# A change to a kernel

A Trainium2 kernel in raw Bass. Each change is traced through the code before it is run; then its result is given, and at the end why.

## The inputs

From the reference program:

~~~python
D_MODEL = 1024
BATCH = 1
SEQ = 256
DEPTH = 2
GRID_W = 64
CTX_LEN = 256
N_MIXERS = 4
BLOCK = 128
WINDOW = 128
WIN_HEADS = 16
WIN_KV = 4
WIN_HD = 64
AX_HEADS = 8
AX_KV = 2
AX_HD = 128
ML_HEADS = 4
ML_DK = 128
ML_DV = 256
ML_CHUNK = 128
D_FF = 2816
ROPE_THETA = 10000.0
EPS = 1e-6
NEG = -1e30
DEPTH_2 = 1
HEAD_DIM = 64
N_NSA_HEADS = 8
N_NSA_KV = 2
NSA_GROUP = N_NSA_HEADS // N_NSA_KV
N_FOX_HEADS = 8
D_NSA = N_NSA_HEADS * HEAD_DIM
D_FOX = N_FOX_HEADS * HEAD_DIM
D_MIX = D_NSA + D_FOX
D_KV = N_NSA_KV * HEAD_DIM
D_PROJ = D_NSA + 6 * D_KV + 3 * N_NSA_HEADS + 3 * D_FOX + N_FOX_HEADS
CMP_BLOCK = 32
CMP_STRIDE = 16
CMP_HIDDEN = 128
SEL_BLOCK = 64
SEL_TOPK = 16
WINDOW_2 = 512
Q_BLOCK = 128
N_EXPERTS = 32
TOP_K = 4
D_FF_2 = D_MODEL
SWIGLU_LIMIT = 7.0
SWIGLU_ALPHA = 1.702
PLE_DIM = 256
NEG_2 = -1e30
FORCED_SCORE = 1e9
_drawn_inputs = setup_inputs
def setup_inputs(seed=0):
    out = dict(first_inputs(seed))
    for name, value in second_inputs(seed + 1).items():
        if name != "x":
            out[name + "_2"] = value
    return out
def setup_inputs(seed=0):
    import zlib
    import numpy as np
    out = dict(_drawn_inputs(seed))
    spreads = {}
    factors = {'win_q_norm': 4.206,
     'win_k_norm': 3.993,
     'win_sink': 8.0,
     'pe_cmp_k_2': 3.532,
     'b_router_2': 3.022,
     'b_up_2': 8.0,
     'b_down_2': 8.0,
     'ln_ple_2': 150.082,
     'ln_f_2': 22.85}
    for name, (base, spread) in spreads.items():
        noise = np.random.default_rng([zlib.crc32(name.encode()), seed]).standard_normal(out[name].shape)
        drawn = base * np.exp(spread * noise) if base else spread * noise
        out[name] = jnp.asarray(drawn.astype(out[name].dtype))
    for name, factor in factors.items():
        out[name] = (out[name] * factor).astype(out[name].dtype)
    return out
~~~

## The kernel

This version passes the check below. Parts that the changes do not touch are left out, as marked.

~~~python
from contextlib import ExitStack
import numpy as np
import concourse.bass as bass
from concourse import mybir
F32 = mybir.dt.float32
F32R = mybir.dt.float32r
I32 = mybir.dt.int32
ALU = mybir.AluOpType
ACT = mybir.ActivationFunctionType
AX_X = mybir.AxisListType.X
P = 128
D = 1024
KC = D // P
T = 256
TT = 2 * T
# ... lines 16 to 34 left out
CELL = 2048
CELLS = 6
HALVES = 12
MCELLS = HALVES
# ... lines 39 to 42 left out
for _name, _w in [("cond", 16), ("norm_mix", 16), ("norm_ffn", 16), ("ada_b", 96), ("conv", 264), ("sc_conv", 24),
# ... lines 44 to 51 left out
for _name, _w in [("ident", 128), ("mean", 128), ("head_mean", 128), ("rot", 128), ("before", 128), ("tri", 128),
                  ("ones", 128), ("slot", 128), ("pair", 32), ("band", 1024), ("cos", 256), ("sin", 256)]:
# ... lines 54 to 59 left out
    TAB2[_name] = (_n, _w)
    _n += _w
NTAB2 = _n
DENSE = dict(ada=(1, 48), qkv=(1, 6), win_out=(1, 4), up0=(2, 11), down0=(1, 11), sc_in=(1, 12), sc_out=(1, 4),
             up1=(2, 11), down1=(1, 11), w_in=(1, 11), cmp=(1, 2), w_out=(1, 4), w_ple=(1, 1), gate=(1, 4))
# ... lines 65 to 75 stand in the diff
    for name, (times, items) in DENSE.items():
        plan[name] = dict(times=times, items=items, first=[], source=source, split=split)
        source += times * items
        if name in SPLIT_STAGES:
            split += times * items
    plan["moe"] = dict(first=[])
    for name, base, items in RUNS:
        times = plan[name].get("times", 1)
        if name in ("moe", "w_ple"):
            at = 0
        where = [(at + k) % CELLS for k in range(items)]
        for k, c in enumerate(where):
            same = [x for x in range(items) if where[x] == c]
            n = same.index(k)
            plan[name]["first"].append(dict(cell=c, landed=16 * (loads[c] + n + 1), more=16 * len(same),
                                            before=(name, base + k - CELLS, 0) if n else last[c],
                                            again=(name, base + k - CELLS, 0) if n else (name, base + same[-1], -1)))
        for k, c in enumerate(where):
            loads[c] += times if name != "moe" else 0
            last[c] = (name, base + k, times - 1)
        at = (at + items) % CELLS
    return plan, source
SPLIT_STAGES = ("qkv", "up0", "sc_in", "up1", "w_in", "w_out", "gate")
PLAN, DENSE_ITEMS = plan_weights()
ROUTE_EXP = 5
ROUTE_CHOSEN = 9
H_UPDATES = dict(win_out=8, down0=16, sc_out=24, down1=32, w_out=40, moe=48, ple=56)
NORMS = [dict(T=TT, shift=True, ready=None), dict(T=T, shift=True, ready=H_UPDATES["win_out"]),
         dict(T=T, shift=True, ready=H_UPDATES["down0"]), dict(T=T, shift=True, ready=H_UPDATES["sc_out"]),
         dict(T=T, shift=False, ready=H_UPDATES["down1"], gain="ln1"),
         dict(T=T, shift=False, ready=None, gain="gn", groups=2),
         dict(T=T, shift=False, ready=H_UPDATES["w_out"], gain="ln2"),
# ... lines 108 to 119 left out
def build(nc, wdense, wmoe, small_d, tab_d, tab2_d, x_d, ctx_d, p_d, wg_d, wr_d, bup_d, bdown_d, out_d):
    with ExitStack() as stack:
# ... lines 122 to 125 left out
        ring = sb("ring", [P, MCELLS * CELL])
        ring_at = nc.sbuf_base - MCELLS * CELL * 4
        hT = sb("hT", [P, KC, TT])
        aT_ = sb("aT", [P, KC * TT])
        aT_at = nc.sbuf_base - KC * TT * 4
        A = sb("A", [P, 11264])
        A_at = nc.sbuf_base - 11264 * 4
        W = sb("W", [P, 3072])
        sq = sb("sq", [P, 2, TT])
        rstd = sb("rstd", [P, TT])
# ... lines 136 to 146 left out
        ps = stack.enter_context(nc.psum_tensor("ps", [P, 8, 512], F32))
        def vec(name, a=0, b=None):
            o, w = SMALL[name]
            return small[:, o + a:o + (w if b is None else b)]
# ... lines 151 to 153 left out
        ident = table("ident")
        aT = aT_[:].rearrange("p (c t) -> p c t", c=KC)
        aL = aT_[:, 0:KC * T].rearrange("p (c t) -> p c t", c=KC)
        landed = [sem(f"weights_landed{c}") for c in range(CELLS)]
        consts_in = sem("consts_in")
        h_in = sem("h_in")
        conds_ready = sem("conds_ready")
        ada_out, ada_copied, ada_turned = sem("ada_out"), sem("ada_copied"), sem("ada_turned")
        mod_ready = sem("mod_ready")
# ... lines 163 to 167 left out
        wd_hi = placed("wd_hi", ring_at + 4 * CELLS * CELL, 2 * CELL)[:].rearrange("p (b k n) -> p b k n", b=2, k=KC)
        wd_lo = placed("wd_lo", ring_at + 4 * (CELLS + 2) * CELL, 2 * CELL)[:].rearrange("p (b k n) -> p b k n", b=2, k=KC)
        aT_hi = placed("aT_hi", aT_at, KC * TT)[:].rearrange("p (c t) -> p c t", c=KC)
        aT_lo = placed("aT_lo", ring_at + 4 * (CELLS + 4) * CELL, KC * TT)[:].rearrange("p (c t) -> p c t", c=KC)
        aL_hi = placed("aL_hi", ring_at + 4 * (CELLS + 4) * CELL, KC * T)[:].rearrange("p (c t) -> p c t", c=KC)
        aL_lo = placed("aL_lo", ring_at + 4 * (CELLS + 5) * CELL, KC * T)[:].rearrange("p (c t) -> p c t", c=KC)
        split_hi, split_lo = sem("split_hi"), sem("split_lo")
        def cell(c):
            return ring[:, c * CELL:(c + 1) * CELL].rearrange("p (k n) -> p k n", k=KC)
        def has_landed(e, name, k, i=0):
            x = PLAN[name]["first"][k]
            e.wait_ge(landed[x["cell"]], i * x["more"] + x["landed"])
            return cell(x["cell"])
        def split_count(name, k, i=0):
            return PLAN[name]["split"] + i * PLAN[name]["items"] + k + 1
        def may_split(e, name, k, i=0):
            if k >= 2:
                e.wait_ge(*used(name, k - 2, i))
            elif not isinstance(i, int):
                e.wait_ge(*used(name, PLAN[name]["items"] - 1, i - 1))
            elif name != SPLIT_STAGES[0]:
                last = SPLIT_STAGES[SPLIT_STAGES.index(name) - 1]
                e.wait_ge(*used(last, PLAN[last]["items"] - 1, PLAN[last]["times"] - 1))
        def modulated(g):
            return 3 + 2 * (g + 1) + sum(v % 6 in (1, 4) for v in range(g + 1))
# ... lines 193 to 201 stand in the diff
        vall = A[:, 7168:8192].rearrange("p (t d) -> p t d", t=4)
        winPT = [A[:, 8192 + 1024 * b:9216 + 1024 * b].rearrange("p (k q) -> p k q", k=4) for b in range(2)]
        winL = [x.rearrange("p (h s k) -> p h s k", h=2, s=2) for x in (W[:, 0:2048], A[:, 2048:4096])]
        rope_tmp = A[:, 8192:8704].rearrange("p (b t) -> p b t", b=2)
        rt = A[:, 9216:10240].rearrange("p (b t) -> p b t", b=2)
        ff = A[:, 0:FC * TT]
        qk_proj, qk_sq, qk_ss, qk_root = sem("qk_proj"), sem("qk_sq"), sem("qk_ss"), sem("qk_root")
        qk_inv, qk_scaled, qk_rot, qk_rope = sem("qk_inv"), sem("qk_scaled"), sem("qk_rot"), sem("qk_rope")
        qk_width = lambda t: TT if t < 2 else T
        qk_bank = lambda t: ps[:, (0, 1, 5)[t % 3], 0:qk_width(t)]
        v_proj, v_ready, kd_ready = sem("v_proj"), sem("v_ready"), sem("kd_ready")
        att_s, att_l, att_nm = sem("att_s"), sem("att_l"), sem("att_nm")
        att_e, att_inv, att_p, att_t = sem("att_e"), sem("att_inv"), sem("att_p"), sem("att_t")
        att_pt, att_o, att_out = sem("att_pt"), sem("att_o"), sem("att_out")
        wo_out = sem("wo_out")
        ffs = [{k: sem(f"ffn{L}_{k}") for k in ("up", "center", "shift", "silu", "act", "fed", "down")} for L in range(2)]
# ... lines 218 to 224 stand in the diff
        def sc_buf(kind, b):
# ... lines 226 to 232 stand in the diff
                return dict(win_out=wo_out, sc_in=sc_proj, sc_out=sc_out)[name], 2 * k + 2
            if name in ("up0", "up1"):
                return ffs[int(name[-1])]["up"], i * 22 + 2 * k + 2
            if name in ("down0", "down1"):
                S = ffs[int(name[-1])]
                return (S["fed"], k + 1) if k < 10 else (S["down"], KC)
            if name == "w_in":
                return (tm_proj, {2: 1, 9: 2, 10: 3}[k]) if k in (2, 9, 10) else \
                    (in_proj, 2 * (k + 1) if k < 2 else 2 * k)
            if name == "cmp":
                return cmp_proj, k + 1
            if name == "w_out":
# ... lines 245 to 247 left out
            if name == "gate":
# ... lines 249 to 267 left out
        st_rows = [hT[:, :, T:TT], A[:, 8512:8512 + KC * T].rearrange("p (c t) -> p c t", c=KC)]
        L2 = W[:, 0:2048].rearrange("p (b s k) -> p b s k", b=4, s=2)
        PT2 = W[:, 2048:3072].rearrange("p (b k) -> p b k", b=2)
# ... lines 271 to 281 left out
        def up_cells(k):
            return ring[:, k * CELL:(k + 2) * CELL].rearrange("p (q k h n) -> p k h q n", q=2, k=4, h=2)
        def down_cells(k):
            return ring[:, k * CELL:(k + 2) * CELL].rearrange("p (h k n) -> p k h n", h=2, k=4)
# ... lines 286 to 311 left out
        b_up = W[:, 0:16 * PASSES]
        b_down = W[0:NE, 2048:3072]
        b_raw = W[0:2 * NE, 1024:2048]
# ... lines 315 to 331 left out
        moe = {k: sem("moe_" + k) for k in MOE_SEMS}
# ... lines 333 to 361 left out
        def _(sp):
            def load(name, k, i, replaced):
                p = PLAN[name]
                c = p["first"][k]["cell"]
                if replaced is not None:
                    sp.wait_ge(*free(*replaced))
                sp.dma_start(ring[:, c * CELL:(c + 1) * CELL], wdense[p["source"] + k + i * p["items"]]).then_inc(landed[c], 16)
            def stream(name):
                p = PLAN[name]
                for k in range(p["items"]):
                    load(name, k, 0, p["first"][k]["before"])
                if p["times"] > 1:
                    with sp.Fori(1, p["times"]) as i:
                        for k in range(p["items"]):
                            _, item, ago = p["first"][k]["again"]
# ... lines 377 to 387 stand in the diff
            sp.wait_ge(ffs[1]["down"], KC)
            sp.dma_start(tab2[:], tab2_d).then_inc(tab2_in, 16)
            stream("cmp")
            stream("w_out")
            sp.wait_ge(b_o, 32)
# ... lines 393 to 396 left out
            sp.dma_start(hT[:, 0:2, T:TT], p_d).then_inc(p_in, 16)
            def load_cell(k, e):
                sp.dma_start(ring[:, k * CELL:(k + 1) * CELL], wmoe[ORDER[k] + e * MCELLS]).then_inc(moe_landed[k], 16)
            def expert_weights():
                for k in range(MCELLS):
                    if k < CELLS:
                        sp.wait_ge(*free(*PLAN["moe"]["first"][k]["before"]))
                    elif k == CELLS:
# ... lines 405 to 426 left out
            stream("w_ple")
            stream("gate")
# ... lines 429 to 432 left out
        def _(pool):
            def dup_keys():
                for t in range(2):
                    pool.wait_ge(qk_rope, 3 * (t + 1))
                    for g in range(2 * t, 2 * t + 2):
                        for half in range(2):
                            pool.tensor_copy(kd[64 * half:64 * half + 64, g * TT:(g + 1) * TT],
# ... lines 440 to 473 left out
            stage2()
        @block.scalar
        def _(act):
            def consts():
                act.dma_start(small[:], small_d).then_inc(consts_in, 16)
# ... lines 479 to 487 stand in the diff
                act.activation(unread[:, column:column + 1], table("ones", 0, 1), function)
            def round_item(name, k, i=0):
                w = has_landed(act, name, k, i)
                may_split(act, name, k, i)
                act.activation(wd_hi[:, k % 2], w, ACT.Copy).then_inc(split_hi, 1)
            def first_items():
                for g in range(FIRST_GROUPS):
                    ada_copy(g)
                for k in range(2):
                    round_item("qkv", k)
            def norm(n, src=None, before=lambda: None):
# ... lines 499 to 501 left out
                for c in range(KC):
                    if x["ready"]:
                        act.wait_ge(h_updated, x["ready"] - (0 if n == 8 else (KC - 1 - c)))
                    if c >= 2:
                        act.wait_ge(norm_sum, 8 * n + c - 1)
# ... lines 507 to 512 stand in the diff
                    for c in range(KC):
                        for s in range(Tn // T):
                            act.wait_ge(norm_scaled, x["scaled0"] + c * (Tn // T) + s + 1)
                            cols = slice(s * T, (s + 1) * T)
                            shift = dict(bias=mod[:, 48 * layer + 24 * which + c, s:s + 1]) if x["shift"] else {}
                            act.activation((aT_hi if Tn == TT else aL_hi)[:, c, cols], sq[:, c % 2, cols] if Tn == TT else aL[:, c, :],
                                           ACT.Identity if x["shift"] else ACT.Copy, **shift).then_inc(norm_hi, 1)
            def window_qkv():
# ... lines 521 to 525 left out
                for t in range(10):
# ... lines 527 to 532 left out
                    if t in (1, 2, 3, 5):
                        round_item("qkv", {1: 2, 2: 3, 3: 4, 5: 5}[t])
# ... lines 535 to 538 left out
                    if t in QKV_GROUPS:
                        ada_copy(QKV_GROUPS[t])
                root(9)
            def win_attention():
                def exps(c):
                    for b in range(2):
# ... lines 545 to 550 left out
                        act.activation(st[:, 12 + 2 * b:14 + 2 * b], st[:, 4 + 2 * b:6 + 2 * b], ACT.Exp,
                                       bias=vec("sink", 2 * c + b, 2 * c + b + 1)).then_inc(att_e, 1)
# ... lines 553 to 563 left out
                for c in range(10):
# ... lines 565 to 570 left out
                    if c - 1 in ATT_GROUPS:
                        ada_copy(ATT_GROUPS[c - 1])
            def ffn(L, Tn):
                S = ffs[L]
                bring_in(ACT.Silu, L)
                with act.Fori(0, 2) as i:
                    for j in range(11):
# ... lines 578 to 584 left out
                        act.activation(ffn_buf(2, b, Tn), ffn_buf(0, b, Tn), ACT.Silu).then_inc(S["silu"], 1)
# ... lines 586 to 590 left out
            def short_conv():
                for n in range(KC):
                    b = n % 2
                    for k in sc_due(n):
                        round_item("sc_in", k)
# ... lines 596 to 600 left out
                    act.activation(sc_buf(2, b), sc_buf(1, b), ACT.Copy, scale=vec("sc_conv", 8 + n, 9 + n)).then_inc(sc_center, 1)
            def block2_in():
                for f in range(16):
                    for k in w_in_due(f):
                        round_item("w_in", k)
# ... lines 606 to 620 left out
                round_item("w_in", 10)
# ... lines 622 to 701 left out
            def ple():
                for n in range(KC):
                    if n in (2, 4):
                        round_item("gate", n // 2 + 1)
# ... lines 706 to 708 left out
                    act.activation(sq[:, n % 2, 0:T], ps[:, n % 4, T:TT], ACT.Sigmoid).then_inc(ple_sig, 1)
            consts()
            act.wait_ge(h_in, 32)
            act.wait_ge(mod_ready, 1)
# ... lines 713 to 715 left out
            for k in range(2):
                round_item("up0", k)
            norm(1)
            ffn(0, T)
            for k in range(2):
                round_item("sc_in", k)
            norm(2)
            short_conv()
            for k in range(2):
                round_item("up1", k)
            norm(3)
            ffn(1, T)
            for k in range(2):
                round_item("w_in", k)
# ... lines 730 to 734 left out
            for k in range(2):
                round_item("w_out", k)
            act.wait_ge(b_out, 8)
            norm(5, oT2)
            for k in range(2, 4):
                round_item("w_out", k)
# ... lines 741 to 745 left out
            for k in range(2):
                round_item("gate", k)
# ... lines 748 to 750 left out
        @block.vector
        def _(dve):
            def constants():
                dve.memset(conds, 0.0).then_inc(conds_ready, 1)
# ... lines 755 to 762 stand in the diff
                    n = 8 * g + 4 * a
                    dve.tensor_tensor(mod[:, n:n + 4, :], ps[:, 7, 0:16].rearrange("p (b a s) -> p a b s", b=4, a=2)[:, a],
                                      vec("ada_b", n, n + 4).unsqueeze(2).broadcast_to([P, 4, 2]), ALU.add).then_inc(mod_ready, 1)
                if g % 6 in (1, 4):
                    layer, which = g // 6, g % 6 // 4
                    gain = vec(("norm_mix", "norm_ffn")[which], 8 * layer, 8 * layer + 8)
                    dve.wait_ge(mod_ready, modulated(g) - 1)
                    dve.scalar_tensor_tensor(out=ag[:, 2 * layer + which], in0=mod[:, 8 * g:8 * g + 8, :], scalar=1.0,
                                             in1=gain.unsqueeze(2).broadcast_to([P, 8, 2]),
                                             op0=ALU.add, op1=ALU.mult).then_inc(mod_ready, 1)
            def split_item(name, k, i=0):
                dve.wait_ge(split_hi, split_count(name, k, i))
                dve.tensor_tensor(wd_lo[:, k % 2], cell(PLAN[name]["first"][k]["cell"]), wd_hi[:, k % 2].bitcast(F32),
                                  ALU.subtract).then_inc(split_lo, 1)
            def invert(n):
                cols = slice(0, NORMS[n]["T"] * NORMS[n]["groups"])
                dve.wait_ge(norm_root, n + 1)
                dve.reciprocal(rstd[:, cols], rstd[:, cols]).then_inc(norm_inv, 1)
            def norm(n, src=None):
# ... lines 782 to 784 left out
                def scaled(c, s):
                    return sq[:, c % 2, s * T:(s + 1) * T] if Tn == TT else aL[:, c, :]
                def scale(c, s):
                    gain = ag[:, n, c, s:s + 1] if n < 4 else vec(x["gain"], c, c + 1)
                    r = c * G // KC if G > 1 else s
                    if Tn == TT and c >= 2:
# ... lines 791 to 794 left out
                def split(c, s):
                    hi, lo = ((aT_hi, aT_lo) if Tn == TT else (aL_hi, aL_lo))
                    hi, lo = hi[:, c, s * T:(s + 1) * T].bitcast(F32), lo[:, c, s * T:(s + 1) * T]
                    dve.wait_ge(norm_hi, x["split0"] + c * S + s + 1)
                    if x["shift"]:
                        dve.scalar_tensor_tensor(out=lo, in0=scaled(c, s), scalar=mod[:, 48 * (n // 2) + 24 * (n % 2) + c, s:s + 1], in1=hi,
# ... lines 801 to 807 stand in the diff
                        if c < KC:
                            scale(c, s)
                    for s in range(S):
                        if c >= 1 and x["split"]:
                            split(c - 1, s)
            def window_qkv():
                def rope(t):
# ... lines 815 to 822 left out
                    dve.tensor_tensor(dst, dst, rope_tmp[:, b, :], ALU.add).then_inc(qk_rope, 1)
                for t in range(10):
                    b = t % 2
                    if t in (1, 2, 4, 6):
                        split_item("qkv", {1: 2, 2: 3, 4: 4, 6: 5}[t])
# ... lines 828 to 830 left out
                    dst, gain = (kn[:, t, :], vec("k_gain")) if t < 2 else (qall[:, t - 2, :], qg[:])
# ... lines 832 to 835 left out
                    if t - 1 in QKV_GROUPS:
                        modulation(QKV_GROUPS[t - 1])
                rope(9)
            def win_attention():
                def scores(c):
# ... lines 841 to 844 left out
                    for b in range(2):
                        dve.memset(st[:, 30:31], 0.0)
                        for s in range(2):
                            dve.tensor_tensor_reduce(winL[c % 2][:, b, s, :], ps[:, 2 * b + s, :], table("band", s * TT, (s + 1) * TT), 1.0, -3e38,
                                                     ALU.add, ALU.max, st[:, 2 * b + s:2 * b + s + 1]).then_inc(att_l, 1)
                        dve.wait_ge(att_l, 4 * c + 2 * b + 2)
                        dve.tensor_scalar(st[:, 4 + 2 * b:6 + 2 * b], st[:, 2 * b:2 * b + 2], vec("sink", 2 * c + b, 2 * c + b + 1), -1.0,
                                          ALU.max, ALU.mult).then_inc(att_nm, 1)
                def sums(c):
                    st = stats[:, 32 * (c % 2):32 * (c % 2) + 32]
                    dve.wait_ge(att_e, 6 * c + 6)
                    dve.tensor_tensor(st[:, 16:20], st[:, 8:12], st[:, 12:16], ALU.add).then_inc(att_inv, 1)
# ... lines 857 to 863 left out
                for c in range(9):
# ... lines 865 to 868 left out
                    if c - 2 in ATT_GROUPS:
                        modulation(ATT_GROUPS[c - 2])
            def residual(signal, Tn, gate):
                for n in range(KC):
                    dve.wait_ge(signal, n + 1)
                    for s in range(Tn // T):
                        dst = hT[:, n, s * T:(s + 1) * T]
                        y = ps[:, n, s * T:(s + 1) * T]
                        dve.scalar_tensor_tensor(out=dst, in0=y, scalar=mod[:, gate + n, s:s + 1], in1=dst,
                                                 op0=ALU.mult, op1=ALU.add).then_inc(h_updated, 1)
            def ffn(L, Tn, after):
                S = ffs[L]
                with dve.Fori(0, 2) as i:
                    for j in range(11):
                        jj, b = i * 11 + j, j % 2
                        for s in range(2):
# ... lines 885 to 887 left out
                            dve.scalar_tensor_tensor(out=c[:, :, 1:T], in0=y[:, :, 0:T - 1],
                                                     scalar=conv(L, 0, s)[:, bass.ds(jj, 1)], in1=c[:, :, 1:T],
                                                     op0=ALU.mult, op1=ALU.add).then_inc(S["shift"], 1)
                            dve.wait_ge(S["shift"], jj * 4 + 2 * s + 1)
                            dve.scalar_tensor_tensor(out=c[:, :, 0:T - 1], in0=y[:, :, 1:T],
                                                     scalar=conv(L, 2, s)[:, bass.ds(jj, 1)], in1=c[:, :, 0:T - 1],
                                                     op0=ALU.mult, op1=ALU.add).then_inc(S["shift"], 1)
                        if j + 2 < 11:
                            split_item(f"up{L}", j + 2, i)
                    with dve.If(i < 1):
                        for k in range(2):
                            split_item(f"up{L}", k, i + 1)
                for k in range(2):
                    split_item(after, k)
                residual(S["down"], Tn, 48 * L + 40)
            def short_conv():
                for n in range(KC):
                    b = n % 2
                    for k in sc_due(n):
                        split_item("sc_in", k)
                    w = lambda tap: vec("sc_conv", 8 * tap + n, 8 * tap + n + 1)
# ... lines 909 to 916 left out
                    dve.scalar_tensor_tensor(out=o[:, 1:T], in0=cu[:, 0:T - 1], scalar=w(0), in1=o[:, 1:T],
                                             op0=ALU.mult, op1=ALU.add).then_inc(sc_shift, 1)
                    dve.wait_ge(sc_shift, 2 * n + 1)
                    dve.scalar_tensor_tensor(out=o[:, 0:T - 1], in0=cu[:, 1:T], scalar=w(2), in1=o[:, 0:T - 1],
                                             op0=ALU.mult, op1=ALU.add).then_inc(sc_shift, 1)
# ... lines 922 to 927 left out
            def block2_in():
# ... lines 929 to 942 left out
                dve.tensor_tensor(as2(0), z, vec("b_fg").unsqueeze(1).broadcast_to([P, 2, 8]), ALU.add).then_inc(gate_x, 1)
# ... lines 944 to 952 left out
            def attention2():
                PER = 84
                with dve.Fori(0, 2) as i:
# ... lines 956 to 961 left out
                    def scores(u):
                        b, kind = u % 4, u % 4
# ... lines 964 to 985 left out
                    def sums(u):
                        b, kind = u % 4, u % 4
# ... lines 988 to 1001 left out
                        for s in range(2):
# ... lines 1003 to 1006 left out
                            else:
                                gate = gates[:, s, bass.ds(i * 12 + 3 * (u // 4) + kind, 1)]
                                dve.tensor_scalar(Lu, Lu, inv, gate, ALU.mult, ALU.mult).then_inc(b_p, 1)
# ... lines 1010 to 1015 left out
            def plain_residual(signal, src, value=lambda n: n + 1):
                for n in range(KC):
                    dve.wait_ge(signal, value(n))
                    dve.tensor_tensor(hT[:, n, 0:T], src(n), hT[:, n, 0:T], ALU.add).then_inc(h_updated, 1)
            def route():
# ... lines 1021 to 1046 left out
                for s in range(2):
                    step(dve.tensor_tensor_reduce(ew[:, s, :], ew[:, s, :], chosen[:, s, :], 1.0, 0.0, ALU.mult, ALU.add, rst[:, 2 + s:3 + s]))
# ... lines 1049 to 1056 left out
                step(dve.scalar_tensor_tensor(out=pos[:, :, 0:NE], in0=ps[:, 5, 0:2 * NE].rearrange("p (s n) -> p s n", s=2),
                                              scalar=1.0, in1=chosen, op0=ALU.add, op1=ALU.mult))
# ... lines 1059 to 1062 left out
                step(dve.tensor_scalar(pos[:, :, 0:NE], pos[:, :, 0:NE], -1.0, None, ALU.add))
                own()
            def spill():
# ... lines 1066 to 1072 left out
                step(dve.scalar_tensor_tensor(out=key, in0=key, scalar=-1.0, in1=table("slot", 0, groups), op0=ALU.add, op1=ALU.subtract))
                for r in range(LATER):
                    step(dve.tensor_scalar(later[:, :, r * NE:(r + 1) * NE], pos[:, :, 0:NE], float(-CAP * (r + 1)), None, ALU.add))
# ... lines 1076 to 1082 left out
                for s in range(2):
                    step(dve.tensor_tensor(left[:, s, 0:groups], later[:, s, 0:groups], done, ALU.add))
                for j in range(SPILL):
                    step(dve.tensor_scalar(mine, key, first8[:, j:j + 1], None, ALU.is_equal))
                    own()
                    step(dve.tensor_tensor(mine_e, mine[:, 0:NE], mine[:, NE:2 * NE], ALU.add))
                    own()
                    step(dve.tensor_tensor(mine_e, mine_e, mine[:, 2 * NE:3 * NE], ALU.add))
                    own()
                    step(dve.tensor_tensor_reduce(junk[:, 0:NE], mine_e, table("slot", 0, NE), 1.0, 0.0, ALU.mult, ALU.add, spill_f[:, j:j + 1]))
                    for s in range(2):
                        own()
                        step(dve.tensor_tensor_reduce(junk, mine, later[:, s, 0:groups], 1.0, 0.0, ALU.mult, ALU.add, pos[:, s, NE + j:NE + j + 1]))
                        own()
                        step(dve.tensor_tensor_reduce(junk[:, 0:NE], mine_e, wt[:, s, 0:NE], 1.0, 0.0, ALU.mult, ALU.add, wt[:, s, NE + j:NE + j + 1]))
# ... lines 1098 to 1101 left out
                    step(dve.tensor_reduce(b_up[:, 16 * (NE + j):16 * (NE + j + 1)], by_expert, AX_X, ALU.add))
                    own()
                dve.tensor_copy(spill_e[:], spill_f).then_inc(spill_ready, 1)
            def experts(M):
# ... lines 1106 to 1110 left out
                def one(p, e):
# ... lines 1112 to 1118 left out
                    for j in range(2):
# ... lines 1120 to 1122 left out
                        dve.tensor_tensor(m_gl[:, j].rearrange("p c h n -> p (c h) n"), ps[:, 6 + j, :].rearrange("p (c n) -> p c n", c=8),
                                          b_up[:, bass.ds(e * 16 + 8 * j, 8)].unsqueeze(2).broadcast_to([P, 8, CAP]),
                                          ALU.add).then_inc(moe["glu"], 1)
# ... lines 1126 to 1129 left out
                        dve.scalar_tensor_tensor(out=m_up[:, j], in0=l, scalar=1.0, in1=g, op0=ALU.add, op1=ALU.mult).then_inc(moe["glu"], 1)
# ... lines 1131 to 1143 left out
            def ple():
                for n in range(KC):
                    if n in (2, 4):
                        split_item("gate", n // 2 + 1)
                    dve.wait_ge(ple_sig, n + 1)
                    dve.tensor_tensor(W[:, (n % 2) * T:(n % 2 + 1) * T], ps[:, n % 4, 0:T], sq[:, n % 2, 0:T], ALU.mult).then_inc(ple_x, 1)
# ... lines 1150 to 1166 stand in the diff
            ffn(0, T, "sc_in")
            dve.wait_ge(h_updated, H_UPDATES["down0"])
            norm(2)
            short_conv()
            dve.wait_ge(h_updated, H_UPDATES["sc_out"])
            norm(3)
            ffn(1, T, "w_in")
            dve.wait_ge(h_updated, H_UPDATES["down1"])
# ... lines 1175 to 1179 left out
            for k in range(2):
                split_item("w_out", k)
            norm(5, oT2)
            for k in range(2, 4):
                split_item("w_out", k)
            plain_residual(w_out_done, lambda n: ps[:, n, 0:T])
            dve.wait_ge(h_updated, H_UPDATES["w_out"])
# ... lines 1187 to 1192 left out
            for k in range(2):
                split_item("gate", k)
# ... lines 1195 to 1200 left out
        def _(pe):
# ... lines 1202 to 1207 left out
            def split_tile(out, name, k, half, a_hi, a_lo, signal, i=0):
                x = NORMS[dict(qkv=0, up0=1, sc_in=2, up1=3, w_in=4, w_out=5, gate=7)[name]]
# ... lines 1210 to 1226 left out
                        tokens = slice(s * P, (s + 1) * P)
                        pe.matmul(out, a_hi[:, c, tokens], wd_hi[:, b, c, :], start=(c == 0), stop=False)
                        pe.matmul(out, a_hi[:, c, tokens], wd_lo[:, b, c, :], start=False, stop=False)
                        mm = pe.matmul(out, a_lo[:, c, tokens], wd_hi[:, b, c, :], start=False, stop=(c == KC - 1))
                mm.then_inc(signal, 1)
# ... lines 1232 to 1251 stand in the diff
                norm_sums(0)
                for g in range(FIRST_GROUPS):
                    ada(g)
                    ada_turn(g)
            def norm_sums(n):
                x = NORMS[n]
                Tn, G = x["T"], x["groups"]
                for c in range(KC):
                    pe.wait_ge(norm_sq, 8 * n + c + 1)
                    g = c * G // KC
                    pe.matmul(ps[:, x["bank"], g * T:g * T + Tn], table("mean"), sq[:, c % 2, 0:Tn],
# ... lines 1263 to 1268 stand in the diff
                def square_sum(t):
                    pe.wait_ge(qk_sq, t + 1)
                    if t >= 2:
                        pe.wait_ge(qk_root, t - 1)
                    pe.matmul(ps[:, 2 + t % 2, 0:qk_width(t)], table("head_mean"), sq[:, t % 2, 0:qk_width(t)], start=True, stop=True).then_inc(qk_ss, 1)
# ... lines 1274 to 1280 left out
                for t, (item, half) in enumerate(order):
# ... lines 1282 to 1284 left out
                    split_tile(qk_bank(t), "qkv", item, half, aT_hi[:, :, 0:qk_width(t)], aT_lo[:, :, 0:qk_width(t)], qk_proj)
                    if t == 1:
                        split_tokens([ps[:, 6 + s // 2, (s % 2) * 256:(s % 2) * 256 + 256] for s in range(4)],
                                     "qkv", 1, aT_hi, aT_lo, v_proj)
# ... lines 1289 to 1292 left out
                    if t - 1 in QKV_GROUPS:
                        ada_turn(QKV_GROUPS[t - 1])
                    if t in QKV_GROUPS:
                        if t == 2:
                            pe.wait_ge(v_ready, 4)
                        ada(QKV_GROUPS[t])
# ... lines 1299 to 1301 left out
            def win_attention():
                def scores(c):
# ... lines 1304 to 1306 left out
                    for s in range(2):
                        for b in range(2):
                            half = slice(64 * b, 64 * b + 64)
                            mm = pe.matmul(ps[:, 2 * b + s, :], qall[half, c, s * P:(s + 1) * P], kd[half, g * TT:(g + 1) * TT],
                                           start=True, stop=True)
                    mm.then_inc(att_s, 1)
                def transposes(c):
                    for b in range(2):
                        for s in range(2):
# ... lines 1316 to 1319 left out
                            for k in range(4):
                                mm = pe.transpose(ps[:, 4 + s, k * P:(k + 1) * P], winL[c % 2][:, b, s, k * P:(k + 1) * P], ident)
# ... lines 1322 to 1336 left out
                for c in range(8):
# ... lines 1338 to 1341 left out
                    if c - 1 in ATT_GROUPS:
                        ada_turn(ATT_GROUPS[c - 1])
                    transposes(c)
                    if c in ATT_GROUPS:
                        ada(ATT_GROUPS[c])
# ... lines 1347 to 1352 left out
            def ffn(L, Tn, a_hi, a_lo):
# ... lines 1354 to 1362 left out
                for j in range(11):
                    c = PLAN[f"down{L}"]["first"][j]["cell"]
                    has_landed(pe, f"down{L}", j)
                    w = ring[:, c * CELL:(c + 1) * CELL].rearrange("p (k n) -> p k n", k=2)
                    for k in range(2):
                        kk = 2 * j + k
                        pe.wait_ge(S["act"], kk + 1)
                        for n in range(KC):
                            mm = pe.matmul(ps[:, n, 0:Tn], w[:, k, n * P:(n + 1) * P], act[:, kk, 0:Tn],
                                           start=(kk == 0), stop=(kk == FC - 1))
                            if kk == FC - 1:
# ... lines 1374 to 1376 left out
            def short_conv():
                for n in range(24):
                    m, kind = n // 3, n % 3
                    if m >= 2 and kind == 0:
                        pe.wait_ge(sc_mix, m - 1)
                    split_tile(ps[:, 3 * (m % 2) + kind, 0:T], "sc_in", n // 2, n % 2, aL_hi, aL_lo, sc_proj)
# ... lines 1383 to 1396 left out
                        split_tile(ps[:, f % 4, 0:T], "w_in", item, half, aL_hi, aL_lo, in_proj)
# ... lines 1398 to 1403 left out
            def compress2():
# ... lines 1405 to 1417 left out
                for k in range(2):
                    pe.wait_ge(cmp_act, k + 1)
                    pe.transpose(ps[:, k, T:T + BLOCKS], hid_rows[:, k, :], ident[0:BLOCKS, 0:BLOCKS]).then_inc(cmp_turned, 1)
                pe.wait_ge(cmp_hid, 2)
                pe.matmul(ps[:, 2, 0:BLOCKS], vec("w_cmp2_k"), hid[:, 0, 0:BLOCKS], start=True, stop=True).then_inc(cmp_out, 1)
# ... lines 1423 to 1426 left out
            def attention2():
                pe.wait_ge(cmp_ready, 2)
                pe.wait_ge(tm_copied, 3)
                with pe.Fori(0, 2) as i:
                    def scores(u):
                        h, kind, b, st = u // 4 % 2, u % 4, u % 4, st_rows[u // 8]
# ... lines 1433 to 1460 left out
                    def outputs(u):
                        h, kind, b, st = u // 4 % 2, u % 4, u % 2, st_rows[u // 8]
# ... lines 1463 to 1482 left out
            def route():
# ... lines 1484 to 1488 left out
                for i in range(4):
                    for k in range(4):
                        c = (i % 2) * 4 + k
                        mm = pe.transpose(ps[:, 1 + i, k * P:(k + 1) * P], aL[:, c, (i // 2) * P:(i // 2 + 1) * P], ident)
# ... lines 1493 to 1499 left out
            def turn_weights():
                pe.wait_ge(bias_in, 48)
                for c in range(8):
                    q, h, gl = c // 4, c // 2 % 2, c % 2
                    at = q * 512 + gl * 256 + h * P
                    mm = pe.transpose(ps[:, 6, c * 2 * NE:(c + 1) * 2 * NE], b_raw[:, at:at + P], ident[0:2 * NE, 0:2 * NE])
                mm.then_inc(bias_out, 1)
                pe.wait_ge(route_w, 1)
                for s in range(2):
                    mm = pe.transpose(ps[0:NE, 7, s * P:(s + 1) * P], wt_flat[:, s * NE:(s + 1) * NE], ident)
# ... lines 1510 to 1516 left out
            def experts(M):
                landings = 16 * PASSES * M
                def gather(first=False):
                    for c in range(KC):
                        for s in range(2):
                            mm = pe.matmul(ps[:, 5, c * CAP:(c + 1) * CAP], xt[:, s, c * P:(c + 1) * P], oh[:, s, :],
                                           start=(s == 0), stop=(s == 1))
                            if first and c == 0 and s == 0:
                                mm.then_inc(moe["oht"], 1)
                    mm.then_inc(moe["gather"], 1)
                def pairs(bank, x, k, p, slot, w, first, last):
                    for half in range(2):
                        pe.wait_ge(moe_landed[slot + half], landings + 16 * p + 16)
                    for c in range(4):
                        for h in range(2):
                            mm = pe.matmul(ps[h * CAP:(h + 1) * CAP, bank, :], x[:, k + c, :], w[:, c, h],
                                           start=(first and c == 0), stop=(last and c == 3))
# ... lines 1534 to 1543 left out
                def one(p, e):
                    pe.wait_ge(moe["xg"], since(M, "xg") + p + 1)
                    pe.wait_ge(moe["y"], since(M, "y") + p + 1)
                    for j in range(2):
                        for kh in range(2):
                            slot = 4 * j + 2 * kh
                            pairs(4 + j, xg, 4 * kh, p, slot, up_cells(slot), kh == 0, kh == 1)
                    combine(p)
                    for j in range(2):
                        pe.wait_ge(moe["u"], since(M, "u") + p * 2 + j + 1)
                        for c in range(4):
                            mm = pe.transpose(ps[:, 6 + j, c * P:(c + 1) * P], u[:, j, c * P:(c + 1) * P], ident)
# ... lines 1556 to 1560 left out
                    for s in range(2):
                        mm = pe.transpose(ps[:, 6, s * P:(s + 1) * P], ohw[:, s, :], ident)
                    mm.then_inc(moe["oht"], 1)
                    for kh in range(2):
                        pe.wait_ge(moe["act"], since(M, "act") + p * 2 + kh + 1)
                        slot = 8 + 2 * kh
                        pairs(4, m_act, 4 * kh, p, slot, down_cells(slot), kh == 0, kh == 1)
# ... lines 1568 to 1576 left out
            def ple():
                pe.wait_ge(p_in, 16)
                c = PLAN["w_ple"]["first"][0]["cell"]
                has_landed(pe, "w_ple", 0)
                wp = ring[:, c * CELL:(c + 1) * CELL].rearrange("p (k n) -> p k n", k=2)
                for n in range(KC):
                    if n >= 4:
                        pe.wait_ge(ple_x, n - 3)
                    for k in range(2):
                        pe.matmul(ps[:, n % 4, 0:T], wp[:, k, n * P:(n + 1) * P], hT[:, k, T:TT], start=(k == 0), stop=(k == 1))
                    split_tile(ps[:, n % 4, T:TT], "gate", n // 2, n % 2, aL_hi, aL_lo, ple_proj)
            pe.wait_ge(consts_in, 32)
            first_groups()
# ... lines 1590 to 1595 stand in the diff
            norm(2)
            short_conv()
            norm(3)
            ffn(1, T, aL_hi, aL_lo)
            norm(4)
# ... lines 1601 to 1604 left out
            for n in range(KC):
                split_tile(ps[:, n, 0:T], "w_out", n // 2, n % 2, aL_hi, aL_lo, w_out_done)
# ... lines 1607 to 1615 left out
def _cells(w, kc=KC):
    n = w.shape[1] // (CELL // kc)
    return w.reshape(kc, P, n, CELL // kc).transpose(2, 1, 0, 3).reshape(n, P, CELL)
def _down_cells(w):
    return w.reshape(-1, 2, P, D).transpose(0, 2, 1, 3).reshape(-1, P, CELL)
# ... lines 1621 to 1623 left out
def _tables():
# ... lines 1625 to 1629 left out
    put("ident", i == j)
# ... lines 1631 to 1637 left out
    put("pair", np.arange(P)[:, None] % NE == np.arange(NE)[None, :])
    band = np.zeros((P, 2, TT), np.float32)
# ... lines 1640 to 1661 left out
def lay_out(i):
# ... lines 1663 to 1666 left out
    put("cond", np.stack([_chunks(i["c"]), _chunks(i["c_ctx"])], axis=2).reshape(P, -1))
# ... lines 1668 to 1689 left out
    w_in = i["w_in_2"][0]
    cut = np.cumsum([0, 512, 128, 128, 128, 128, 128, 128, 24, 512, 512, 512, 8])
    col = {n: w_in[:, a:b] for n, a, b in zip("qn kc vc ks vs kw vw gn qf kf vf ff".split(), cut, cut[1:])}
    streamed = [
# ... lines 1694 to 1698 left out
        i["w_cmp1_k_2"][0].reshape(16, P, P).transpose(1, 0, 2).reshape(1, P, CELL),
        i["w_cmp1_v_2"][0].reshape(16, P, P).transpose(1, 0, 2).reshape(1, P, CELL),
# ... lines 1701 to 1705 left out
    up = i["w_up_2"][0].reshape(NE, 2, 4, P, 2, 4, 256).transpose(0, 5, 1, 3, 2, 4, 6).reshape(NE, 8, P, CELL)
    down = i["w_down_2"][0].reshape(NE, 2, 4, P, 2, 512).transpose(0, 1, 4, 3, 2, 5).reshape(NE, 4, P, CELL)
    moe = np.concatenate([up, down], axis=1).reshape(NE * HALVES, P, CELL)
# ... lines 1709 to 1729 left out
~~~

## The check

Each version is built for the chip and then run in the instruction-level simulator with its race detector on. The run must end, and the outputs must be finite and agree with the reference within bounds. A version can fail by a data race, a semaphore race, a deadlock, NaN or inf, wrong values, a read of memory that it has not written, or a refusal by the build. The simulator fills memory that was never written with NaN and refuses most reads of bytes that still belong to an earlier tile.

## Change 1, to the kernel above

~~~diff
--- before.py
+++ after.py
@@ -65,11 +65,12 @@
 GROUP = 4
 GROUPS = 12
 FIRST_GROUPS = 2
-QKV_GROUPS = {2: 2, 4: 3, 6: 4, 8: 5}
-ATT_GROUPS = {0: 6, 1: 7, 2: 8, 3: 9, 4: 10, 5: 11}
-RUNS = [("ada", 0, 8), ("qkv", 0, 4), ("ada", 8, 4), ("qkv", 4, 2), ("ada", 12, 36), ("win_out", 0, 4), ("up0", 0, 11),
-        ("down0", 0, 11), ("sc_in", 0, 12), ("sc_out", 0, 4), ("up1", 0, 11), ("down1", 0, 11), ("w_in", 0, 11),
-        ("cmp", 0, 2), ("w_out", 0, 4), ("moe", 0, CELLS), ("w_ple", 0, 1), ("gate", 0, 4)]
+QKV_GROUPS = {4: 2, 8: 3}
+ATT_GROUPS = {0: 4, 2: 5, 3: 6, 5: 7, 6: 8}
+NORM_GROUPS = {1: 9, 2: 10, 3: 11}
+RUNS = [("ada", 0, 8), ("qkv", 0, 6), ("ada", 8, 28), ("win_out", 0, 4), ("ada", 36, 4), ("up0", 0, 11),
+        ("down0", 0, 11), ("ada", 40, 4), ("sc_in", 0, 12), ("sc_out", 0, 4), ("ada", 44, 4), ("up1", 0, 11), ("down1", 0, 11),
+        ("w_in", 0, 11), ("cmp", 0, 2), ("w_out", 0, 4), ("moe", 0, CELLS), ("w_ple", 0, 1), ("gate", 0, 4)]
 def plan_weights():
     plan, last, loads, at = {}, [None] * CELLS, [0] * CELLS, 0
     source = split = 0
@@ -193,9 +194,9 @@
         def wait(e, s, value):
             if not isinstance(value, int) or value > 0:
                 e.wait_ge(s, value)
-        conds = A[:, 10240:10240 + KC * 32].rearrange("p (k n) -> p k n", k=KC)
-        ada_rows = A[:, 10496:11008]
-        add_halves = A[:, 11008:11012]
+        conds = W[:, 2048:2048 + KC * 34].rearrange("p (k n) -> p k n", k=KC)
+        ada_rows = W[:, 2320:2832]
+        add_parts = W[:, 2832:2836]
         qall = A[:, 0:2048].rearrange("p (c t) -> p c t", c=8)
         kn = A[:, 4096:5120].rearrange("p (c t) -> p c t", c=2)
         kd = A[:, 5120:7168]
@@ -218,7 +219,7 @@
         sc_proj, sc_c, sc_cu, sc_center = sem("sc_proj"), sem("sc_c"), sem("sc_cu"), sem("sc_center")
         sc_shift, sc_mix, sc_out = sem("sc_shift"), sem("sc_mix"), sem("sc_out")
         def ffn_buf(kind, b, Tn):
-            o = (kind * 2 + b) * TT
+            o = (kind * 2 + b) * T
             return W[:, o:o + Tn]
         def conv(L, tap, s):
             return vec("conv", (L * 3 + tap) * 2 * FC + s * FC, (L * 3 + tap) * 2 * FC + (s + 1) * FC)
@@ -226,7 +227,7 @@
             return W[:, (kind * 2 + b) * T:(kind * 2 + b + 1) * T]
         def used(name, k, i):
             if name == "ada":
-                return ada_out, k // GROUP + 1
+                return ada_out, k // 2 + 1
             if name == "qkv":
                 return (v_proj, 1) if k == 1 else (qk_proj, 2 * max(k, 1))
             if name in ("win_out", "sc_in", "sc_out"):
@@ -377,11 +378,14 @@
                             load(name, k, i, (name, item, i + ago))
             sp.dma_start(hT[:, :, 0:T], x_d).then_inc(h_in, 16)
             sp.dma_start(hT[:, :, T:TT], ctx_d).then_inc(h_in, 16)
-            for name, base, items in RUNS[:5]:
+            def run(name, base, items):
                 for k in range(base, base + items):
                     load(name, k, 0, PLAN[name]["first"][k]["before"])
-            for name in ("win_out", "up0", "down0", "sc_in", "sc_out", "up1", "down1"):
-                stream(name)
+            for name, base, items in RUNS[:RUNS.index(("w_in", 0, 11))]:
+                if PLAN[name]["times"] > 1:
+                    stream(name)
+                else:
+                    run(name, base, items)
             sp.dma_start(gw[:, 0], wg_d).then_inc(gw_in, 16)
             sp.dma_start(gw[:, 1], wr_d).then_inc(gw_in, 16)
             stream("w_in")
@@ -479,9 +483,9 @@
                 act.dma_start(tab[:], tab_d).then_inc(consts_in, 16)
                 act.wait_ge(consts_in, 32)
                 act.wait_ge(conds_ready, 1)
-                act.activation(conds[:, :, 0:2], vec("cond").rearrange("p (k s) -> p k s", k=KC), ACT.Silu).then_inc(conds_ready, 1)
+                act.activation(conds[:, :, 2:4], vec("cond").rearrange("p (k s) -> p k s", k=KC), ACT.Silu).then_inc(conds_ready, 1)
             def ada_copy(g):
-                act.wait_ge(ada_out, g + 1)
+                act.wait_ge(ada_out, 2 * g + 2)
                 wait(act, ada_turned, g)
                 act.activation(ada_rows, ps[:, 7, :], ACT.Copy).then_inc(ada_copied, 1)
             def bring_in(function, column):
@@ -507,6 +511,8 @@
                     act.activation(sq[:, c % 2, 0:Tn], src[:, c, 0:Tn], ACT.Square).then_inc(norm_sq, 1)
                 act.wait_ge(norm_sum, 8 * n + 8)
                 act.activation(rstd[:, 0:Tn * G], ps[:, x["bank"], 0:Tn * G], ACT.Sqrt, bias=eps[:, 0:1], scale=float(G)).then_inc(norm_root, 1)
+                if n in NORM_GROUPS:
+                    ada_copy(NORM_GROUPS[n])
                 before()
                 if x["split"]:
                     layer, which = n // 2, n % 2
@@ -755,8 +761,7 @@
                 dve.memset(eps[:], EPS).then_inc(mod_ready, 1)
                 dve.wait_ge(consts_in, 32)
                 dve.tensor_scalar(qg[:], vec("q_gain"), QSCALE, None, ALU.mult).then_inc(mod_ready, 1)
-                halves = ident.rearrange("p (a k m) -> p a k m", a=2, k=2)[:, :, :, 0:2]
-                dve.tensor_tensor(add_halves.rearrange("p (a s) -> p a s", a=2), halves[:, :, 0], halves[:, :, 1], ALU.add).then_inc(mod_ready, 1)
+                dve.tensor_reduce(add_parts, ident.rearrange("p (t m) -> p m t", t=4)[:, 0:4], AX_X, ALU.add).then_inc(mod_ready, 1)
             def modulation(g):
                 dve.wait_ge(ada_turned, g + 1)
                 for a in range(2):
@@ -801,7 +806,11 @@
                                                  op0=ALU.add, op1=ALU.subtract).then_inc(norm_lo, 1)
                     else:
                         dve.tensor_tensor(lo, scaled(c, s), hi, ALU.subtract).then_inc(norm_lo, 1)
-                invert(n)
+                if n > 0:
+                    invert(n)
+                if n in NORM_GROUPS:
+                    modulation(NORM_GROUPS[n])
+                    dve.wait_ge(mod_ready, modulated(NORM_GROUPS[n]))
                 dve.wait_ge(norm_inv, n + 1)
                 for c in range(KC + 1):
                     for s in range(S):
@@ -1150,17 +1159,18 @@
                     dve.wait_ge(ple_x, n + 1)
                     dve.tensor_tensor(hT[:, n, 0:T], W[:, (n % 2) * T:(n % 2 + 1) * T], hT[:, n, 0:T], ALU.add).then_inc(h_updated, 1)
             constants()
+            invert(0)
             for g in range(FIRST_GROUPS):
                 modulation(g)
-            split_item("qkv", 0)
             dve.wait_ge(mod_ready, modulated(FIRST_GROUPS - 1))
             norm(0)
+            split_item("qkv", 0)
             split_item("qkv", 1)
             window_qkv()
             win_attention()
             for k in range(2):
                 split_item("up0", k)
-            dve.wait_ge(mod_ready, modulated(GROUPS - 1))
+            dve.wait_ge(mod_ready, modulated(max(ATT_GROUPS.values())))
             residual(wo_out, T, 16)
             dve.wait_ge(h_updated, H_UPDATES["win_out"])
             norm(1)
@@ -1232,20 +1242,22 @@
             def ada(g):
                 if g:
                     pe.wait_ge(mod_ready, modulated(g - 1))
-                first = PLAN["ada"]["first"][GROUP * g:GROUP * (g + 1)]
-                for x in first:
-                    pe.wait_ge(landed[x["cell"]], x["landed"])
-                pairs = [ring[:, x["cell"] * CELL:(x["cell"] + 2) * CELL].rearrange("p (q k n) -> p k q n", q=2, k=KC) for x in first[::2]]
-                for k in range(4):
-                    for t in range(4):
-                        kk = 4 * (t % 2) + k
-                        mm = pe.matmul(ps[32 * t:32 * t + 32, 7, :], conds[:, kk, :], pairs[t // 2][:, kk], start=(k == 0), stop=(k == 3))
-                mm.then_inc(ada_out, 1)
+                for a in range(2):
+                    pair = PLAN["ada"]["first"][GROUP * g + 2 * a:GROUP * g + 2 * a + 2]
+                    for x in pair:
+                        pe.wait_ge(landed[x["cell"]], x["landed"])
+                    c = pair[0]["cell"]
+                    w = ring[:, c * CELL:(c + 2) * CELL].rearrange("p (q k n) -> p k q n", q=2, k=KC)
+                    for k in range(2):
+                        for t in range(4):
+                            mm = pe.matmul(ps[32 * t:32 * t + 32, 7, :], conds[:, 2 * t + k, 2 - 2 * a:34 - 2 * a], w[:, 2 * t + k],
+                                           start=(a == 0 and k == 0), stop=(a == 1 and k == 1))
+                    mm.then_inc(ada_out, 1)
             def ada_turn(g):
                 pe.wait_ge(ada_copied, g + 1)
                 pe.wait_ge(mod_ready, 3)
                 for b in range(4):
-                    mm = pe.matmul(ps[:, 7, 4 * b:4 * b + 4], ada_rows[:, b * P:(b + 1) * P], add_halves, start=True, stop=True)
+                    mm = pe.matmul(ps[:, 7, 4 * b:4 * b + 4], ada_rows[:, b * P:(b + 1) * P], add_parts, start=True, stop=True)
                 mm.then_inc(ada_turned, 1)
             def first_groups():
                 pe.wait_ge(conds_ready, 2)
@@ -1263,6 +1275,9 @@
                               start=(c % (KC // G) == 0), stop=(c % (KC // G) == KC // G - 1)).then_inc(norm_sum, 1)
             def norm(n):
                 norm_sums(n)
+                if n in NORM_GROUPS:
+                    ada(NORM_GROUPS[n])
+                    ada_turn(NORM_GROUPS[n])
                 if not NORMS[n]["split"]:
                     pe.wait_ge(norm_scaled, NORMS[n]["scaled"])
             def window_qkv():
@@ -1590,6 +1605,7 @@
             window_qkv()
             win_attention()
             pe.wait_ge(att_out, 8)
+            pe.wait_ge(mod_ready, modulated(max(ATT_GROUPS.values())))
             project("win_out", aL, T, wo_out)
             norm(1)
             ffn(0, T, aL_hi, aL_lo)
~~~

### Trace

1. Hunks, in order.
   - Group tables and RUNS: ada items are reordered among ring cells 0..5. Groups 9-11 move to norms 1-3.
   - `conds` becomes W[2048:2320], `ada_rows` W[2320:2832], `add_parts` W[2832:2836].
   - `ffn_buf` stride goes from TT to T.
   - `used("ada")` counts pairs on `ada_out`.
   - SP walks RUNS up to w_in.
   - ACT writes conds columns 2:4, waits `ada_out` 2g+2, and copies in norms.
   - DVE builds `add_parts` with a tensor_reduce, moves `invert(0)` early and `split_item("qkv", 0)` late, and runs modulation in norms.
   - PE `ada` uses two pairs with accumulation in bank 7. It also gets ada/ada_turn in norms and a `mod_ready` wait before win_out.

2. Do pairs stay in adjacent cells? Starts:
   - ada 0-7 at 0; qkv at 2 (ends at 2).
   - ada 8-35 at 2 (ends (2+28)%6=0); win_out 0→4.
   - ada 36-39 on cells 4,5,0,1 →2; up0 →1; down0 →0.
   - ada 40-43 on 0..3 →4; sc_in →4; sc_out →2.
   - ada 44-47 on 2..5 →0; up1 →5, as before the change.
   
   Every ada run starts even with an even length, so `ring[:, c * CELL:(c + 2) * CELL]` never straddles cell 5. Group coverage is 0,1 / 2,3 / 4..8 / 9 / 10 / 11, matching the runs 8, 28, 4, 4, 4.

3. Arithmetic of `ada`.
   - With a=0 the slice 2:34 puts the two conditions in output rows 32t+0,1. With a=1 the slice 0:32 puts them in rows 32t+2,3. The other columns are the memset zeros; 34 columns suffice.
   - t=0..3, k=0..1 gives kk=2t+k, all eight.
   - `start` fires once per quadrant at a=0,k=0. PSUM zero regions are bank × quadrant by the Trainium skill's PSUM page, so the four quadrants do not clear each other, and a=1 accumulates. All 128 rows are written.
   - `add_parts` is [P,4,4] reduced over t: 1 where p%32==m. Column m=2a+s is the old order, so the unpacking in `modulation` still holds. Reducing into W is already done for `b_up`.

4. Counts. Group g ends at `ada_out` 2g+2. Item k is freed at k//2+1: item 7 at 4, item 35 at 18, item 47 at 24. `ada_copy` waits 2g+2. These agree.

5. Start-up. Could `invert(0)` before modulation close a cycle?
   - It needs `norm_root` 1, from the ACT sqrt after PE's `norm_sums(0)`. That comes ahead of `ada(g)` in `first_groups`. The unprinted ACT call presumably passes `first_items` as `before`, which runs after the sqrt.
   - DVE then turns to modulation 0 and 1. No cycle. `norm_inv` is still incremented once per norm.
   - `split_item("qkv", 0)` moves after norm(0). Nothing on ACT before the norm's hi parts waits for it, since `may_split` returns at once for qkv 0 and 1.

6. qkv loads. Group 2 at t=4 needs cells 2..5, last holding qkv 0..3. If freed at `qk_proj` 6, PE would stall on itself. `free` is left out. The old code ran group 4 at t=6 on the cells of qkv 4 and 5, where a `qk_proj` 10 condition would have hung. So the release must come from the splits. `split_item` 3 is at DVE t=2, before PE t=4. Group 3 at t=8 takes cells 0,1 (qkv 4,5, split at t=4 and 6) and 2,3 (ada 8,9). This resolves.

7. Bank 7 during qkv. V tiles go to banks 6 and 7, and `if t == 2: pe.wait_ge(v_ready, 4)` sits inside `if t in QKV_GROUPS`. With keys 4 and 8 that wait never executes, so is ada(2) at t=4 able to write over unread V?
   - In the old order, ACT's `ada_copy` at t=2 needed `ada_out` 3, which needed `v_ready` 4. Copies on ACT therefore had to be issued by the end of iteration 2; on DVE, before modulation at t=3.
   - PE reaches ada(2) only after `square_sum` for recent tiles, with `pe.wait_ge(qk_sq, t + 1)`. If the V copies are on ACT, a square of tile 3 follows them there, and the ScalarE queue is strict FIFO by the skill's PSUM page.
   - The copies and the exact `square_sum` call are left out. This is probably ordered through `qk_sq`, but no printed line proves it. It remains the main open risk.

8. Attention. Keys 0,2,3,5,6.
   - For 2,3: at c=3 PE turns group 5, then ada(6) waits modulation(5) at DVE c=4. The old run of consecutive keys had the same spacing.
   - Last key 6: PE turns at c=7 (loop of 8), ACT copies at 7 (loop of 10), DVE modulates at 8 (loop of 9). All inside.
   - `project` can write bank 7, and now waits modulated(8)=3+18+3=24, which is exactly DVE's count there.

9. Norm 1. SP puts ada 36,37 in cells 4,5 (`ada_out` 18) and 38,39 in 0,1 after `wo_out` 2 and 4. up0 0,1 take cells 2,3, so ACT's early rounding is fed. up0 2 needs `ada_out` 19, which PE's norm(1) provides. Bank 7 residual reads: ACT's last square waits `h_updated` 8, and PE waits all eight `norm_sq` before ada(9). Ordered. The norm's own bank is left out.

10. Norms 2 and 3. ada 40-43 replace down0 items 5..8. sc_in 0,1 use cells 4,5 after down0 9,10, and sc_in 2 waits group 10. ada 44,45 replace sc_in 10,11; 46,47 replace sc_out 0,1; up1 0,1 replace sc_out 2,3. No cycle. Modulation precedes DVE's norm_lo work, so later PE writes into bank 7 are behind its read.

11. Values in time: ag1 comes from g=4, the norm-1 shift from g=3, residual gates 16, 40, 64, 88 from g=2, 5, 8, 11, ag2 from 7, ag3 from 10 and the norm-3 shift from 9. Each is waited for before use, since DVE's `modulated(8)` and the in-norm waits cover them.

12. Does W keep conds until norm 3? winL stops at 2048. `ffn_buf` kinds 0..2 (kind 3 would overflow W at the old stride) stop at 1536. `sc_buf` kinds 0..3 would stop at 2048; kind 2 is the highest printed, and the rest is left out. ff fills A, which conds has now left.

13. Weighing: layouts, counts and load order close. The riskiest access is ada(2) writing bank 7 at t=4 without the `v_ready` wait; `pe.wait_ge(qk_sq, t + 1)` most likely closes it. A pass is expected, with a data race there as the alternative.

Verdict before the run: it passes the check (chance of passing: 66 in 100).

### Result

The version passed the check. It also gave the right result on a Trainium2 chip.

## Why change 1 passed

A near version failed with a data race:

~~~text
PsumBankConflict: PSUM bank conflict (core 0): PE WRITE(ps) and the earlier DVE READ(ps) both use PSUM bank 7, partitions 0-31, and nothing orders them: the earlier instruction is DVE instruction #258 and engine PE is only synchronized with DVE instructions through #256.
Prior Instruction I-3707 : DVE TensorTensor out=[dt.float32@mod_set+136:[[192, 128], [1, 8]]] in=[dt.float32@ps_set+3586:[[4096, 128], [4, 4], [1, 2]], dt.float32@small_set+116:[[754, 128], [1, 4], [0, 2]]] op=AluOpType.add  update:S[mod_ready]++1
[cut]
~~~

From that version to this one:

~~~diff
--- before.py
+++ after.py
@@ -1606,4 +1606,5 @@
             win_attention()
             pe.wait_ge(att_out, 8)
+            pe.wait_ge(mod_ready, modulated(max(ATT_GROUPS.values())))
             project("win_out", aL, T, wo_out)
             norm(1)
~~~

The easiest place to break is the hand-over of bank 7 from the last attention-stage modulation to `project("win_out", aL, T, wo_out)`. `ATT_GROUPS` now ends in `6: 8`. DVE runs `modulation(ATT_GROUPS[c - 2])`, so group 8 falls at c=8, the last trip of `for c in range(9)`. Before the change the last key was 5, so DVE had a later trip whose signals likely covered the read.

The near version's message fits group 8, a=1. `mod_set+136` is 2·68, and 68 = 8·8+4; `ps_set+3586` is bank 7's start, 3584, plus 2. PE was synchronized with DVE only through #256, and the read is #258. So `pe.wait_ge(att_out, 8)` did not cover it. The PE write is likely `project`'s output, since the message does not print it.

The added `pe.wait_ge(mod_ready, modulated(max(ATT_GROUPS.values())))` waits for `modulated(8)` = 3+18+3 = 24. That is the increment of exactly that a=1 add, because 8 % 6 is 2 and no `ag` step follows. DVE's own wait for the same count orders only DVE.

The deciding rule comes from the message: two engines' accesses to one PSUM bank and partitions must be ordered. The Trainium skill's PSUM page agrees, and says the chip raises an error rather than stalling. The near version on a chip: not run.

The trace in hindsight. Step 8 decided it: it placed group 8 at DVE trip 8, said `project` can write bank 7, and counted the new wait as 24. It did not ask what `att_out` 8 left uncovered, and step 13 named another access as the riskiest. Step 6 (the body of `free`), step 7 (where the V copies run and the `square_sum` call), step 5 (`first_items` as `before`), step 9 (the norm's bank) and step 12 (the rest of `sc_buf`) rested on left-out lines or a guess. The simulator's pass settles for that checker that V's banks are ordered before `ada(2)` and that the qkv loads do not hang; it does not show which line does it. The chip run separately gave the right result.

To carry over. When work that reads a shared PSUM bank moves to the last trip of a loop, check that the next engine to write that bank waits for that very read's increment or for a later signal that covers it, and not just for another chain's signal that does not cover it or a wait on the reader's own engine.
